# A change to a kernel

A Trainium2 kernel in Tile for eight cores. Each change is traced through the code before it is run; then its result is given, and at the end why.

## The inputs

From the reference program:

~~~python
D_MODEL = 1024
BATCH = 1
SEQ = 1024
DEPTH = 1
CHUNK = 64
N_META = 16
EPS = 1e-6
ATT_HEADS = 8
ATT_KV_HEADS = 2
ATT_HEAD_DIM = 64
WINDOW = 128
WINDOW_CHUNKS = WINDOW // CHUNK
GLA_HEADS = 4
GLA_DK = 64
GLA_DV = 128
GLA_GATE_RANK = 16
GLA_GATE_TEMP = 16.0
D_FF = 2816
ATT_Q = ATT_HEADS * ATT_HEAD_DIM
ATT_KV = ATT_KV_HEADS * ATT_HEAD_DIM
GLA_QK = GLA_HEADS * GLA_DK
GLA_V = GLA_HEADS * GLA_DV
SPLITS = (ATT_Q, ATT_KV, ATT_KV, GLA_QK, GLA_QK, GLA_V, GLA_V, GLA_GATE_RANK, D_MODEL, D_MODEL)
D_IN = ATT_Q + 2 * ATT_KV + 2 * GLA_QK + 2 * GLA_V + GLA_GATE_RANK + 2 * D_MODEL
kernel_name = "hybrid_swa_sink_alibi_gla_macaron_meta"
_drawn_inputs = setup_float32
def setup_float32(seed: int = 0) -> dict:
    key = jax.random.key(0)
    ks = jax.random.split(key, 24)
    f32 = jnp.float32
    def nrm(k, shape, scale):
        return jax.random.normal(k, shape, f32) * scale
    def gain(k, shape):
        return 1.0 + 0.02 * jax.random.normal(k, shape, f32)
    return {
        "x": nrm(ks[0], (BATCH, SEQ, D_MODEL), 1.0),
        "meta_tokens": nrm(ks[1], (N_META, D_MODEL), 1.0),
        "ffn1_norm": gain(ks[2], (DEPTH, D_MODEL)),
        "ffn1_w_gate": nrm(ks[3], (DEPTH, D_MODEL, D_FF), D_MODEL ** -0.5),
        "ffn1_w_up": nrm(ks[4], (DEPTH, D_MODEL, D_FF), D_MODEL ** -0.5),
        "ffn1_w_down": nrm(ks[5], (DEPTH, D_FF, D_MODEL), D_FF ** -0.5),
        "mix_norm": gain(ks[6], (DEPTH, D_MODEL)),
        "w_in": nrm(ks[7], (DEPTH, D_MODEL, D_IN), D_MODEL ** -0.5),
        "gla_gate_w": nrm(ks[8], (DEPTH, GLA_GATE_RANK, GLA_QK), GLA_GATE_RANK ** -0.5),
        "gla_gate_b": nrm(ks[9], (DEPTH, GLA_QK), 0.1),
        "gla_out_norm": gain(ks[10], (DEPTH, GLA_DV)),
        "att_sinks": nrm(ks[11], (DEPTH, ATT_HEADS), 1.0),
        "w_branch_att": nrm(ks[12], (DEPTH, ATT_Q, D_MODEL), ATT_Q ** -0.5),
        "w_branch_gla": nrm(ks[13], (DEPTH, GLA_V, D_MODEL), GLA_V ** -0.5),
        "w_out": nrm(ks[14], (DEPTH, D_MODEL, D_MODEL), D_MODEL ** -0.5),
        "ffn2_norm": gain(ks[15], (DEPTH, D_MODEL)),
        "ffn2_w_gate": nrm(ks[16], (DEPTH, D_MODEL, D_FF), D_MODEL ** -0.5),
        "ffn2_w_up": nrm(ks[17], (DEPTH, D_MODEL, D_FF), D_MODEL ** -0.5),
        "ffn2_w_down": nrm(ks[18], (DEPTH, D_FF, D_MODEL), D_FF ** -0.5),
        "final_norm": gain(ks[19], (D_MODEL,)),
    }
def setup_float32(seed=0):
    import zlib
    import numpy as np
    out = dict(_drawn_inputs(seed))
    spreads = {}
    factors = {'ffn1_norm': 5.711,
     'mix_norm': 4.098,
     'gla_gate_b': 3.993,
     'gla_out_norm': 8.0,
     'att_sinks': 64.0,
     'ffn2_norm': 20.742,
     'final_norm': 8.045}
    for name, (base, spread) in spreads.items():
        noise = np.random.default_rng([zlib.crc32(name.encode()), seed]).standard_normal(out[name].shape)
        drawn = base * np.exp(spread * noise) if base else spread * noise
        out[name] = __import__('jax').numpy.asarray(drawn.astype(out[name].dtype))
    for name, factor in factors.items():
        out[name] = (out[name] * factor).astype(out[name].dtype)
    return out
def setup_inputs():
    return {k: jnp.asarray(v).astype(jnp.bfloat16) for k, v in setup_float32(0).items()}
~~~

## The kernel

This version passes the check below. Parts that the changes do not touch are left out, as marked.

~~~python
import numpy as np
from concourse import bass, mybir
from concourse.libnrt import (
    PhysicalAddress,
    get_dma_mask_from_physical,
    logical_to_physical_core_id,
)
F32 = mybir.dt.float32
BF16 = mybir.dt.bfloat16
F32R = mybir.dt.float32r
AF = mybir.ActivationFunctionType
ALU = mybir.AluOpType
ET = mybir.EngineType
EPS = 1e-6
NEG = -1.0e30
DEPTH = 3
def input_shard_spec():
    return {
        "x": (None, ("core_a", "core_b"), None),
        "meta_tokens": (("core_a", "core_b"), None),
        "ffn1_w_gate": (None, None, "hbm"),
        "ffn1_w_up": (None, None, "hbm"),
        "ffn1_w_down": (None, "hbm", None),
        "ffn2_w_gate": (None, None, "hbm"),
        "ffn2_w_up": (None, None, "hbm"),
        "ffn2_w_down": (None, "hbm", None),
    }
def _target(arm, rank):
    lg = arm.logical - arm.logical % 8 + rank
    ph = logical_to_physical_core_id(lg, arm.node_id_4, trn_type="TRN2")
    pa = PhysicalAddress.from_phys(ph)
    return pa, get_dma_mask_from_physical(arm.pa.phys, ph)
def _mask_between(arm, src, dst):
    base = arm.logical - arm.logical % 8
    s = logical_to_physical_core_id(base + src, arm.node_id_4, trn_type="TRN2")
    d = logical_to_physical_core_id(base + dst, arm.node_id_4, trn_type="TRN2")
    return get_dma_mask_from_physical(s, d)
def _bits(mask):
    return bin(mask).count("1")
def kernel(tc, ins, outs):
    nc = tc.nc
    out = outs[0]
    PE, ACT, DVE, POOL, SP = nc.tensor, nc.scalar, nc.vector, nc.gpsimd, nc.sync
# ... lines 44 to 58 left out
    for r in range(8):
        rk[r, :, 0] = NEG if r == 0 else 0.0
        rk[r, :, 1:8] = (np.arange(7) < r).astype(np.float32)[None, :]
        rk[r, :, 24 + r % 2] = 1.0
# ... lines 63 to 67 left out
    with pool_w as W, pool_a as A, pool_p as P, tc.manual_schedule():
        def sb(shape, dt, tag, bufs=1):
            return A.tile(shape, dt, tag=tag, name=tag, bufs=bufs)
        def ps():
            return P.tile([128, 512], F32, tag="mm", name="mm", bufs=6)
        def pt():
            return P.tile([128, 8, 128], BF16, tag="tr", name="tr", bufs=2)
        bulk = []
        def after(inst, other):
            tc.add_manual_dep(
                inst, other.name,
                mybir.DependencyInfo(mybir.DependencyClass.Sync, mybir.DependencyReason.DATA), reason="pace the weight stream",
            )
        marks = {}
        def wload(dst, src, depth=DEPTH):
            d = SP.dma_start(out=dst, in_=src)
            if len(bulk) >= depth:
                after(d.ins, bulk[-depth])
            bulk.append(d.ins)
        x = ins["x"]
        wg = W.tile([128, 8, 1408], BF16, tag="wg", name="wg1")
        wu = W.tile([128, 8, 1408], BF16, tag="wu", name="wu1")
        wd = W.tile([128, 11, 1024], BF16, tag="wd", name="wd1")
        def wview(n):
            return tuple(ins[f"ffn{n}_w_{w}"][0].rearrange("(k p) n -> p k n", p=128) for w in ("gate", "up", "down"))
# ... lines 93 to 101 left out
        ACT.preload_act_table_set("silu_and_others")
        SP.dma_start(out=identt[:], in_=id_d[:, :])
        SP.dma_start(out=xin[:, 1, :], in_=x[0, 128:256, :])
        POOL.dma_start(out=g1row[:], in_=ins["ffn1_norm"][0].rearrange("(k p) -> k p", p=128))
        POOL.dma_start(out=metai[:], in_=ins["meta_tokens"][:, :])
        for w_, d_ in ((wg, g_d), (wu, u_d)):
            for k in (0, 4):
                SP.dma_start(out=w_[:, k : k + 4, 0:256], in_=d_[:, k : k + 4, 0:256])
        pid_s = SP.partition_id()
        SP.dma_start(out=rkt[:], in_=rk_d[bass.ds(pid_s, 1), :, :].rearrange("o p f -> (o p) f"))
        pid_v = DVE.partition_id()
        own_c = bass.ds((pid_v % 2) * 128, 128)
# ... lines 114 to 122 left out
        def wt(shape, tag, name):
            return W.tile(shape, BF16, tag=tag, name=name)
        sect = ((1792, 2320), (512, 1280), (1280, 1792), (0, 512), (2320, 3344), (3344, 4368))
        wis = [wt([128, 8, b - a], "wi%d" % i, "wi%d" % i) for i, (a, b) in enumerate(sect)]
        def wi(k, c0, c1):
            for t, (a, b) in zip(wis, sect):
                if a <= c0 and c1 <= b:
                    return t[:, k, c0 - a : c1 - a]
            raise ValueError((c0, c1))
# ... lines 132 to 134 left out
        for a, b in ((0, 3), (3, 6), (6, 9), (9, 11)):
            wload(wd[:, a:b, :], d_d[:, a:b, :])
        SP.dma_start(out=cstt[:], in_=cst_d[:, :])
        gatew = sb([17, 256], BF16, "gatew")
        SP.dma_start(out=gatew[0:16, :], in_=ins["gla_gate_w"][0])
        SP.dma_start(out=gatew[16:17, :], in_=ins["gla_gate_b"][:, :])
        sinkt = sb([128, 8], BF16, "sinkt")
        SP.dma_start(out=sinkt[:], in_=ins["att_sinks"][0].partition_broadcast(128))
        goutt = sb([128, 128], BF16, "goutt")
        SP.dma_start(out=goutt[:], in_=ins["gla_out_norm"][0].partition_broadcast(128))
        gft = sb([128, 512], BF16, "gft")
        gft4 = sb([128, 256], BF16, "gft4")
# ... lines 147 to 159 left out
        def extra(t, a, k):
            return t[:, 8192 + a : 8192 + a + k * 128].rearrange("p (k n) -> p k n", k=k)
# ... lines 162 to 192 left out
        for c in range(4):
            SP.dma_start(out=gft4[c * 32 : c * 32 + 32, :], in_=ins["final_norm"][c * 256 : c * 256 + 256].partition_broadcast(32))
        for c in range(2):
            SP.dma_start(out=gft[c * 64 : c * 64 + 64, :], in_=ins["final_norm"][c * 512 : c * 512 + 512].partition_broadcast(64))
        rcv1 = sb([128, 8, 128], BF16, "rcv1")
        evm = sb([128, 8, 32], BF16, "evm")
# ... lines 199 to 202 left out
        rb2 = sb([128, 2, 128], F32, "rb2")
        cc_guard = tc.collective(
            replica_groups=[list(range(8))],
            shared_outs=[rcv1[:], evm[:], kvp[:], every[:], xg2[:], rb2[:]],
            sems=8,
        )
        with cc_guard as cc:
            sem = list(cc.sems)
            def pair_send(pieces, wait=True):
                for arm in tc.SwitchCoreId([ET.Pool], n=256):
                    me = arm.logical % 8
                    pa, mask_ = _target(arm, me ^ 1)
                    for dst, src, s in pieces:
                        cc.remote_dma(dst, src, remote_sem=s, pid=pa.pnc, routing_id=pa.rid, dma_engine_mask=mask_)
                for dst, src, s in pieces if wait else ():
                    cc.wait_inc(s, 16, acquire=[dst])
            def ring_send(dst, src, s):
                for arm in tc.SwitchCoreId([ET.Pool], n=256):
                    me = arm.logical % 8
                    pa, mask_ = _target(arm, (me + 1) % 8)
                    cc.remote_dma(dst, src, remote_sem=s, pid=pa.pnc, routing_id=pa.rid, dma_engine_mask=mask_)
                    cc.wait_inc(s, _bits(_mask_between(arm, (me + 7) % 8, me)), acquire=[dst])
            ones_b = sb([128, 128], BF16, "ones_b")
            POOL.memset(ones_b[:], 1.0)
# ... lines 227 to 232 left out
            def powrs(dst, src, n, width):
                t = sb(list(src.shape), F32, "powt", bufs=2)
                POOL.tensor_scalar(out=t[:], in0=src, scalar1=1.0 / n, scalar2=EPS, op0=ALU.mult, op1=ALU.add)
                POOL.tensor_tensor(out=dst, in0=t[:], in1=mhalf[0 : src.shape[0], 0:width], op=ALU.pow)
# ... lines 237 to 239 left out
            def bcast(dst, col, n):
                dg = sb([128, 128], F32R, "diag", bufs=2) if n == 128 else sb([16, 16], F32R, "diagm")
                DVE.tensor_scalar(out=dg[0:n, 0:n], in0=ident[0:n, 0:n], scalar1=col, scalar2=None, op0=ALU.mult)
                PE.matmul(dst, ones_f[0:n, :], dg[0:n, 0:n], start=True, stop=True)
# ... lines 244 to 247 left out
            def bc(col, n):
                return col.unsqueeze(2).to_broadcast([128, 4, n])
            def ptm(name):
                return P.tile([128, 8, 128], BF16, tag="mm", name=name, bufs=6)
# ... lines 252 to 256 left out
            for t, a in ((0, 0), (0, 1), (1, 0), (2, 0), (1, 1)):
                for i in range(4 if t < 2 else 8):
                    k = a * 4 + i
                    if t == 2:
                        PE.transpose(pxm[:, k // 2, k % 2 * 4 : k % 2 * 4 + 4], metai[:, k * 128 : (k + 1) * 128], ident[0:4, 0:4])
                    else:
                        PE.transpose(px[t][a][:, i, :], xin[:, t, k * 128 : (k + 1) * 128], ident)
            pxmv = pxm[:, 0:4, 0:8].rearrange("p a (b n) -> p a b n", b=2)
            gmv = gcol[:, 0:8].rearrange("p (a b) -> p a b", b=2).unsqueeze(3).to_broadcast([128, 4, 2, 4])
            xgm = xg[:, :, 256:260].rearrange("p (a b) n -> p a b n", b=2)
            def xg_out(t, a):
                ks = slice(a * 4, a * 4 + 4)
                DVE.tensor_tensor(out=xg[:, ks, t * 128 : t * 128 + 128], in0=px[t][a][:, 0:4], in1=bc(gcol[:, ks], 128), op=ALU.mult)
# ... lines 270 to 283 left out
            def h1_part(t, a):
                ks = slice(a * 4, a * 4 + 4)
                if t == 1:
                    DVE.tensor_scalar(out=h1[:, ks, 0:128], in0=px[1][a][:, 0:4], scalar1=rkt[:, 25:26], scalar2=None, op0=ALU.mult)
                else:
                    DVE.scalar_tensor_tensor(
                        out=h1[:, ks, 0:128], in0=px[0][a][:, 0:4], scalar=rkt[:, 24:25], in1=h1[:, ks, 0:128], op0=ALU.mult, op1=ALU.add,
                    )
# ... lines 292 to 294 left out
            def ffn_mm(p, wgu, i, f, rhs_of, c0, c1):
                for k in range(8):
                    PE.matmul(p[:, c0:c1], wgu(i, k, f), rhs_of(k), start=(k == 0), stop=(k == 7))
            def ffn_act(pg, pu, n, r, hdst):
                tg = sb([128, 272], F32, "sc", bufs=3)
                DVE.tensor_tensor(out=tg[:, 0:n], in0=pg[:, 0:n], in1=r, op=ALU.mult)
                sg = sb([128, 272], BF16, "sg", bufs=2)
                ACT.activation(out=sg[:, 0:n], in_=tg[:, 0:n], func=AF.Silu)
                su = sb([128, 272], BF16, "su", bufs=2)
                DVE.scalar_tensor_tensor(out=su[:, 0:n], in0=pu[:, 0:n], scalar=0.5, in1=r, op0=ALU.mult, op1=ALU.mult)
                for dst, c in hdst:
                    DVE.tensor_tensor(out=dst, in0=su[:, c], in1=sg[:, c], op=ALU.mult)
            def h_dst(f):
                return [(hT[:, f, 0:128], own_c), (hT[:, f, 128:256], par_c), (hT[:, f, 256:260], slice(256, 260))]
            w1 = lambda i, k, f: (wg, wu)[i][:, k, f * 128 : (f + 1) * 128]
            first = []
            for f in range(11):
                pg, pu = ps(), ps()
                ffn_mm(pg, w1, 0, f, lambda k: xg[:, k, :], 0, 260)
                ffn_mm(pu, w1, 1, f, lambda k: xg[:, k, :], 0, 260)
                if f == 0:
                    first = [(pg, pu)]
# ... lines 317 to 344 left out
            def down_mm(m, fs):
                for f in fs:
                    PE.matmul(pd[m][:, 0:132], wd[:, f, m * 128 : (m + 1) * 128], hT[:, f, 128:260], start=(f == 0), stop=(f == 10))
            for m in range(8):
# ... lines 349 to 352 left out
                elif m > 1:
                    pd.append(ps())
                down_mm(m, range(10 if m < 2 else 0, 11))
                p_ = pd[m]
                gate_i = ACT.activation(out=snd1[:, m, :], in_=p_[:, 0:128], func=AF.Copy)
                add_i = DVE.tensor_tensor(out=sndm[:, m, :], in0=p_[:, 128:132], in1=h1[:, m, 128:132], op=ALU.add)
                DVE.scalar_tensor_tensor(out=bias[:, m, :], in0=dist_t, scalar=-(2.0 ** -(m + 1)), in1=msk[:], op0=ALU.mult, op1=ALU.add)
                if m == 3:
                    pair_send([(rcv1[:, 0:4, :], snd1[:, 0:4, :], sem[0])])
            pair_send([(rcv1[:, 4:8, :], snd1[:, 4:8, :], sem[1])], False)
            cc.remote_dma_broadcast_einops(evm[:], sndm[:].rearrange("p k i -> p (k i)"), remote_sem=sem[7], repeat="R p f -> S p R f")
            cc.wait_inc(sem[1], 16, acquire=[rcv1[:, 4:8, :]])
            u = sb([128, 8, 144], BF16, "u")
            sq = sb([128, 8, 144], BF16, "sq")
            after(bulk[marks["wi2"]], add_i.ins)
            DVE.tensor_tensor(out=h1[:, 0:4, 0:128], in0=h1[:, 0:4, 0:128], in1=rcv1[:, 0:4, :], op=ALU.add)
            POOL.tensor_tensor(out=h1[:, 4:8, 0:128], in0=h1[:, 4:8, 0:128], in1=rcv1[:, 4:8, :], op=ALU.add)
            cc.wait_inc(sem[7], 16, acquire=[evm[:]])
            evmv = evm[:].rearrange("p (r s) (k i) -> p s k r i", s=2, k=8)
            POOL.tensor_tensor(out=h1[:, :, 128:144].rearrange("p k (r i) -> p k r i", i=4), in0=evmv[:, 0], in1=evmv[:, 1], op=ALU.add)
            def u_out(m):
                DVE.tensor_scalar(out=u[:, m, 0:128], in0=h1[:, m, 0:128], scalar1=gcol[:, 8 + m : 9 + m], scalar2=None, op0=ALU.mult)
# ... lines 375 to 388 left out
            def pst():
                return P.tile([128, 512], F32, tag="tr", name="trf", bufs=2)
            def sumsq(sq, n):
                p_ = pst()
                for k in range(8):
                    PE.matmul(p_[:, 0:1], sq[:, k, 0:128], ones_b[:, 0:1], start=(k == 0), stop=(k == 7))
                if n > 128:
                    for k in range(8):
                        PE.matmul(p_[0 : n - 128, 1:2], sq[:, k, 128:n], ones_b[:, 0:1], start=(k == 0), stop=(k == 7))
                return p_
            def rstd_cols(p_, n):
                w = 2 if n > 128 else 1
                c = sb([128, 2], F32, "ncol", bufs=2)
                POOL.memset(c[:], 1.0)
                DVE.tensor_copy(out=c[:, 0:1], in_=p_[:, 0:1])
                if n > 128:
                    DVE.tensor_copy(out=c[0 : n - 128, 1:2], in_=p_[0 : n - 128, 1:2])
                powrs(c[:, 0:w], c[:, 0:w], 1024, w)
                return c
            def rstd_rows(c, n):
                p_ = pst()
                bcast(p_[:, 0:128], c[:, 0:1], 128)
                if n > 128:
                    bcast(p_[:, 128:n], c[0 : n - 128, 1:2], n - 128)
                return p_
            def proj_fm(dst, cols, n0, n1):
                for k in range(8):
                    PE.matmul(dst, cols(k), u[:, k, n0:n1], start=(k == 0), stop=(k == 7))
            def proj_tm(dst, c0, c1, t0, t1):
                for k in range(8):
                    PE.matmul(dst, u[:, k, t0:t1], wi(k, c0, c1), start=(k == 0), stop=(k == 7))
            def wcols(c0, c1):
                return lambda k: wi(k, c0, c1)
            pga = ps()
            proj_tm(pga[:, 144:272], 640, 768, 0, 128)
# ... lines 424 to 437 left out
            def rbx(k, n=128):
                return rb[:, 0:n].unsqueeze(1).to_broadcast([128, k, n])
            paq = [ps(), ps()]
            def aq_mm(i):
                for j in range(2):
                    proj_fm(paq[i][:, j * 128 : j * 128 + 128], wcols(i * 256 + j * 128, i * 256 + j * 128 + 128), 0, 128)
# ... lines 444 to 449 left out
            after(bulk[marks["wi5"]], gate_i.ins)
            ring_send(kvp[:], kvo[:], sem[5])
            pz = ps()
            pzv = pz[:, 0:288].rearrange("p (b n) -> p b n", b=2)
# ... lines 454 to 458 left out
            def aq_out(i):
                DVE.scalar_tensor_tensor(
                    out=aq[:, 2 * i : 2 * i + 2, :], in0=paq[i][:, 0:256].rearrange("p (a n) -> p a n", a=2), scalar=0.125, in1=rbx(2),
                    op0=ALU.mult, op1=ALU.mult,
                )
# ... lines 464 to 500 left out
            def kcat_own(g):
                for t in range(2):
                    DVE.tensor_tensor(
                        out=kcat[t * 64 : t * 64 + 64, g, 128:272], in0=pk[g * 64 : g * 64 + 64, 0:144],
                        in1=rb[g * 64 : g * 64 + 64, :], op=ALU.mult,
                    )
# ... lines 507 to 515 left out
            def gq_mm(b):
                proj_fm(pgq[:, b * 128 : (b + 1) * 128], wcols(768 + b * 128, 896 + b * 128), 0, 128)
# ... lines 518 to 551 left out
            def score_mm(h, alloc=ps):
                rows = slice((h % 2) * 64, (h % 2) * 64 + 64)
                p_ = alloc()
                PE.matmul(p_[:, 0:272], aq[rows, h // 2, :], kcat[rows, h // 4, :], start=True, stop=True)
                return p_
            def score_out(h, p_):
                sc = sb([128, 272], F32, "sc", bufs=3)
                DVE.tensor_tensor_reduce(
                    out=sc[:], in0=p_[:, 0:272], in1=bias[:, h, :], scale=-1.0, scalar=nsink[:, h : h + 1],
                    op0=ALU.add, op1=ALU.min, accum_out=nmx[:, h : h + 1],
                )
                ACT.activation(out=pb[:, h, :], in_=sc[:], func=AF.Exp, scale=-1.0, bias=nmx[:, h : h + 1], accum_out=sm_[:, h : h + 1])
# ... lines 564 to 592 left out
            POOL.memset(ball[:], 0.0)
            cc.remote_dma_broadcast_einops(every[:], mine[:], remote_sem=sem[2], repeat="R p f -> S p R f")
            cc.wait_inc(sem[2], 16, acquire=[every[:]])
            after(bulk[marks["wb"] + 1], gate_i.ins)
            ps2, ps3 = score_mm(2, pst), score_mm(3, pst)
# ... lines 598 to 600 left out
            def gr_mm(ks):
                for k in ks:
                    PE.matmul(pgr[:], u[:, k, 0:128], wi(k, 1792, 2304), start=(k == 0), stop=(k == 7), skip_group_check=True)
            gr_mm(range(4))
            ps4, ps5 = score_mm(4, lambda: p45[0]), score_mm(5, lambda: p45[1])
            for h, p_ in ((2, ps2), (3, ps3), (4, ps4), (5, ps5)):
                score_out(h, p_)
# ... lines 608 to 622 left out
            def att_out(par):
                DVE.tensor_tensor(
                    out=att.rearrange("p (b t) n -> p t b n", t=2)[:, par], in0=pat[par][:, 0:256].rearrange("p (b n) -> p b n", b=2),
                    in1=caus_t.unsqueeze(1).to_broadcast([128, 2, 128]), op=ALU.mult,
                )
# ... lines 628 to 641 left out
            for h in range(8):
                if h in (5, 7):
                    ACT.activation(out=pb[:, h, :], in_=pb[:, h, :], func=AF.Copy, scale=rsm[:, h : h + 1])
                else:
                    DVE.tensor_scalar(out=pb[:, h, :], in0=pb[:, h, :], scalar1=rsm[:, h : h + 1], scalar2=None, op0=ALU.mult)
            ACT.activation(out=tgr[:], in_=pgr[:], func=AF.Tanh, scale=rch[:])
            def gates_mm(q4, p_=None, blocks=range(4)):
                p_ = p_ or ps()
                for i in blocks:
                    c0 = 2320 + (q4 * 4 + i) * 128
                    proj_fm(p_[:, i * 128 : (i + 1) * 128], wcols(c0, c0 + 128), 0, 128)
                return p_
            def gates_out(q4, p_):
                gz = sb([128, 4, 128], BF16, "sc", bufs=3)
                DVE.tensor_tensor(out=gz[:], in0=p_[:].rearrange("p (a n) -> p a n", a=4), in1=rbx(4), op=ALU.mult)
                def tanh():
                    ACT.activation(out=gts[:, q4 * 4 : q4 * 4 + 4, :], in_=gz[:], func=AF.Tanh, scale=0.5)
                return tanh
            pg0 = gates_mm(0)
            pg1 = gates_mm(1)
            DVE.tensor_tensor(out=wgt[:, :, 1:8], in0=wgt[:, :, 1:8], in1=wmask, op=ALU.mult)
            DVE.scalar_tensor_tensor(out=sgr[:], in0=tgr[:], scalar=1.0, in1=pgr[:], op0=ALU.add, op1=ALU.mult)
            S = sm
            spt = sb([128, 2, 128], F32, "sq")
            Sp, St = spt[:, 0, :], spt[:, 1, :]
            NP = 3
            mc = sb([128, 8, 16], BF16, "um")
            POOL.tensor_copy(out=mc[:], in_=pb[:, :, 256:272])
            def e_(j, b):
                return every[:, j, b * 128 : (b + 1) * 128]
            def w_(j, b):
                return wgt[:, b, j + 1 : j + 2]
            for j in range(NP):
                POOL.tensor_scalar(out=St if j else Sp, in0=e_(j, 1), scalar1=w_(j, 1), scalar2=None, op0=ALU.mult)
                if j:
                    POOL.tensor_tensor(out=Sp, in0=Sp, in1=St, op=ALU.add)
            for b in range(2):
                for h in range(2):
                    rows = slice(h * 64, h * 64 + 64)
                    r = 4 * b + 2 * h
                    DVE.tensor_scalar(
                        out=S[rows, b, :].rearrange("p (a v) -> p a v", a=2), in0=every[rows, r : r + 2, 260:324],
                        scalar1=wgt[rows, b, 0:1], scalar2=None, op0=ALU.mult,
                    )
            for j in range(7):
                for b in range(2):
                    if b == 0 or j >= NP:
                        DVE.scalar_tensor_tensor(out=S[:, b, :], in0=e_(j, b), scalar=w_(j, b), in1=S[:, b, :], op0=ALU.mult, op1=ALU.add)
            DVE.tensor_tensor(out=S[:, 1, :], in0=S[:, 1, :], in1=Sp, op=ALU.add)
            for b in range(2):
                DVE.scalar_tensor_tensor(
                    out=sst[:, 1, b, :], in0=S[:, b, :], scalar=eb[:, b, 63:64], in1=kv0[:, b, :], op0=ALU.mult, op1=ALU.add,
                )
            pTm = sb([128, 128], BF16, "pTm")
            pTp = [pt(), pt()]
            for s in range(2):
                for h in range(8):
                    PE.transpose(pTp[s][:, h, :], pb[:, h, s * 128 : (s + 1) * 128], ident)
            ACT.activation(out=pT[:, 0], in_=pTp[0][:], func=AF.Copy)
            ACT.activation(out=pT[:, 1], in_=pTp[1][:], func=AF.Copy)
            pg2 = gates_mm(2)
            pmt = pt()
            PE.transpose(pmt[:, 0, :], mc[:].rearrange("p h m -> p (h m)"), ident)
            ACT.activation(out=pTm[:], in_=pmt[:, 0, :], func=AF.Copy)
            po = pst()
            for g in range(2):
                hs = slice(4 * g, 4 * g + 4)
                o_ = po[g * 64 : g * 64 + 64, :]
                PE.matmul(o_, kvp[:, 128 + g * 64 : 192 + g * 64], pT[:, 0, hs, :].rearrange("p h n -> p (h n)"), start=True, stop=False, skip_group_check=True)
                PE.matmul(o_, kvo[:, 128 + g * 64 : 192 + g * 64], pT[:, 1, hs, :].rearrange("p h n -> p (h n)"), start=False, stop=False, skip_group_check=True)
                for j in range(4):
                    PE.matmul(o_[:, j * 128 : (j + 1) * 128], mavm[:, g * 4 + j, :], pTm[:], start=False, stop=(j == 3), skip_group_check=True)
            ACT.activation(out=ya.rearrange("p j n -> p (j n)"), in_=po[:], func=AF.Copy)
            tanh0 = gates_out(0, pg0)
            ACT.activation(out=sst[:, 0], in_=S[:], func=AF.Copy)
            tanh1 = gates_out(1, pg1)
            pg3 = gates_mm(3, None, (0, 1))
            POOL.tensor_tensor(
                out=sgr[:].rearrange("p (h v) -> p h v", h=4), in0=sgr[:].rearrange("p (h v) -> p h v", h=4),
                in1=gch[:].unsqueeze(1).to_broadcast([128, 4, 128]), op=ALU.mult,
            )
            h1g = sb([128, 8, 128], F32, "t4")
            POOL.tensor_tensor(out=h1g[:], in0=h1[:, :, 0:128], in1=gcol[:, 16:24].unsqueeze(2).to_broadcast([128, 8, 128]), op=ALU.mult)
            mixed = sb([128, 8, 128], BF16, "t10")
            def branch(w, y, half, g0, dst):
                p_ = ps()
                for i in range(4):
                    m = half * 4 + i
                    for k in range(4):
                        PE.matmul(p_[:, i * 128 : (i + 1) * 128], w[:, k, m * 128 : (m + 1) * 128], y[:, k, :], start=(k == 0), stop=(k == 3))
                def out_():
                    g_ = gts[:, g0 + half * 4 : g0 + half * 4 + 4, :].rearrange("p a n -> p (a n)")
                    DVE.scalar_tensor_tensor(out=dst, in0=g_, scalar=1.0, in1=p_[:], op0=ALU.add, op1=ALU.mult)
                return out_
            bra = [sb([128, 512], BF16, "kcat"), sb([128, 512], BF16, "t1")]
            gss = sb([128, 4], F32, "gss")
            grs = sb([128, 4], F32, "grs")
            pos = [ps(), ps()]
            for c in range(2):
                for b in range(2):
                    for h in range(2):
                        rows = slice(h * 64, h * 64 + 64)
                        PE.matmul(
                            pos[h][c * 64 : (c + 1) * 64, b * 128 : (b + 1) * 128], qe[rows, b, c * 64 : (c + 1) * 64], sst[rows, c, b, :],
                            start=(b == 0), stop=False, skip_group_check=True,
                        )
            for h in range(2):
                for b in range(2):
                    PE.matmul(
                        pos[h][:, b * 128 : (b + 1) * 128], att[:, 2 * b + h, :], gv[:, (2 * b + h) * 128 : (2 * b + h + 1) * 128],
                        start=False, stop=True, skip_group_check=True,
                    )
            for h in range(2):
                for b in range(2):
                    junk2 = sb([128, 128], BF16, "su", bufs=2)
                    ACT.activation(out=junk2[:], in_=pos[h][:, b * 128 : (b + 1) * 128], func=AF.Square, accum_out=gss[:, 2 * b + h : 2 * b + h + 1])
            powrs(grs[:], gss[:], 128, 4)
            for h in range(4):
                DVE.tensor_tensor(
                    out=og[:, h, :], in0=pos[h % 2][:, (h // 2) * 128 : (h // 2 + 1) * 128], in1=sgr[:, h * 128 : (h + 1) * 128], op=ALU.mult,
                )
            tanh0()
            tanh2 = gates_out(2, pg2)
            br0 = branch(wba, ya, 0, 0, bra[0][:])
            br1 = branch(wba, ya, 1, 0, bra[1][:])
            dgo = sb([128, 4, 128], BF16, "az")
            for h in range(4):
                if h % 2:
                    ACT.activation(out=dgo[:, h, :], in_=ident, func=AF.Copy, scale=grs[:, h : h + 1])
                else:
                    DVE.tensor_scalar(out=dgo[:, h, :], in0=ident, scalar1=grs[:, h : h + 1], scalar2=None, op0=ALU.mult)
            tanh1()
            br0()
            gates_mm(3, pg3, (2,))
            pog = [pst(), pst()]
            for h in range(4):
                PE.matmul(pog[h // 2][:, h % 2 * 128 : h % 2 * 128 + 128], og[:, h, :], dgo[:, h, :], start=True, stop=True)
            gates_mm(3, pg3, (3,))
            DVE.tensor_copy(out=yb[:, 0:2], in_=pog[0][:, 0:256].rearrange("p (h n) -> p h n", h=2))
            ACT.activation(out=yb[:, 2:4], in_=pog[1][:, 0:256].rearrange("p (h n) -> p h n", h=2), func=AF.Copy)
            br1()
            tanh2()
            gates_out(3, pg3)()
            pB = [ps(), ps()]
            def branch_b(half):
                for i in range(4):
                    m = half * 4 + i
                    for k in range(4):
                        PE.matmul(pB[half][:, i * 128 : (i + 1) * 128], wbg[:, k, m * 128 : (m + 1) * 128], yb[:, k, :], start=(k == 0), stop=(k == 3))
            def mix(qr):
                t2 = sb([128, 256], BF16, "sg", bufs=2)
                g_ = gts[:, 8 + qr * 2 : 10 + qr * 2, :].rearrange("p a n -> p (a n)")
                cs = slice(qr % 2 * 256, qr % 2 * 256 + 256)
                DVE.scalar_tensor_tensor(out=t2[:], in0=g_, scalar=1.0, in1=pB[qr // 2][:, cs], op0=ALU.add, op1=ALU.mult)
                DVE.tensor_tensor(out=mixed[:, qr * 2 : qr * 2 + 2, :].rearrange("p a n -> p (a n)"), in0=bra[qr // 2][:, cs], in1=t2[:], op=ALU.add)
            branch_b(0)
            branch_b(1)
            for qr in range(4):
                mix(qr)
            h2b = sb([128, 8, 128], BF16, "t8")
            sq2 = sb([128, 8, 144], BF16, "sq")
            pw = [ps() for i in range(4)] + [pst() for i in range(2)]
            def wo_mm(m, ks):
                for k in ks:
                    PE.matmul(pw[m][:, 0:128], wo[:, k, m * 128 : (m + 1) * 128], mixed[:, k, :], start=(k == 0), stop=(k == 7))
            def h2_out(m):
                g_ = DVE.scalar_tensor_tensor(out=h2b[:, m, :], in0=pw[m][:, 0:128], scalar=0.5, in1=h1[:, m, 0:128], op0=ALU.mult, op1=ALU.add)
                ACT.activation(out=sq2[:, m, 0:128], in_=h2b[:, m, :], func=AF.Square)
                return g_
            for ks in (range(2), range(2, 4)):
                for m in range(6):
                    wo_mm(m, ks)
            for m in range(8):
                if m >= 6:
                    pw.append(ps())
                wo_mm(m, range(4, 8) if m < 6 else range(8))
                gate_i = DVE.scalar_tensor_tensor(out=xg2[:, 0, m, :], in0=pw[m][:, 0:128], scalar=hgc[:, m : m + 1], in1=h1g[:, m, :], op0=ALU.mult, op1=ALU.add)
                if m == 5:
                    h2_out(0)
                    h2_out(1)
            after(bulk[marks["w2_3"] + 1], gate_i.ins)
            pair_send([(xg2[:, 1, a : a + 4, :], xg2[:, 0, a : a + 4, :], sem[3 + a // 4]) for a in (0, 4)])
            for m in range(2, 8):
                h2_out(m)
            ACT.preload_act_table_set("silu_and_others")
            wf2 = lambda i, k, f: w2[f][0][:, k, i, w2[f][1] * 128 : (w2[f][1] + 1) * 128]
            own = lambda k: xg2[:, 0, k, :]
            par_ = lambda k: xg2[:, 1, k, :]
            both = lambda k: xg2[:, :, k, :]
            first = []
            def f2_mm(f, rhs_of, c0, splits=(range(8),), parts=(0, 1)):
                for ks in splits:
                    for i, p_ in [(i, first[f][i]) for i in parts]:
                        for k in ks:
                            PE.matmul(p_[:, c0 : c0 + 128], wf2(i, k, f), rhs_of(k), start=(k == 0), stop=(k == 7))
            for f in range(3):
                first.append((ps(), ps()))
                f2_mm(f, own, 0, (range(7), range(7, 8)) if f == 0 else (range(8),))
                if f == 1:
                    c2 = rstd_cols(sumsq(sq2, 128), 128)
            f2_mm(0, par_, 128, parts=(0,))
            f2_mm(0, par_, 128, (range(3),), parts=(1,))
            p_ = rstd_rows(c2, 128)
            f2_mm(0, par_, 128, (range(3, 8),), parts=(1,))
            gate_i = DVE.tensor_copy(out=rb2[:, 0, :], in_=p_[:, 0:128])
            after(bulk[marks["w2_5"]], gate_i.ins)
            pair_send([(rb2[:, 1, :], rb2[:, 0, :], sem[6])])
        rcv2 = W.tile([128, 1024], BF16, tag="wi0", name="rcv2")
        fin = W.tile([128, 8, 1024], BF16, tag="wi5", name="fin")
        POOL.memset(fin[:, 1:8, :], 0.0)
        fsrc = sb([128, 1024], BF16, "t9")
        with tc.collective(replica_groups=[list(range(8))], shared_outs=[rcv2[:], fin[:]], sems=8) as cc:
            sem = list(cc.sems)
            hT2 = sb([128, 11, 256], BF16, "hT")
            rb2v = rb2[:].rearrange("p a n -> p (a n)")
            for f in range(11):
                if f < 3:
                    pg, pu = first[f]
                    if f > 0:
                        f2_mm(f, par_, 128)
                else:
                    pg, pu = ps(), ps()
                    ffn_mm(pg, wf2, 0, f, both, 0, 256)
                    ffn_mm(pu, wf2, 1, f, both, 0, 256)
                ffn_act(pg, pu, 256, rb2v, [(hT2[:, f, :], slice(0, 256))])
            fold = sb([128, 128], F32, "ones_f")
            POOL.tensor_tensor(
                out=fold[:].rearrange("p (a n) -> p a n", a=2), in0=ident[:, 0:64].unsqueeze(1).to_broadcast([128, 2, 64]),
                in1=ident[:, 64:128].unsqueeze(1).to_broadcast([128, 2, 64]), op=ALU.add,
            )
            fold4 = sb([128, 128], F32, "diag", bufs=2)
            POOL.tensor_tensor(
                out=fold4[:].rearrange("p (a n) -> p a n", a=4), in0=fold[:, 0:32].unsqueeze(1).to_broadcast([128, 4, 32]),
                in1=fold[:, 32:64].unsqueeze(1).to_broadcast([128, 4, 32]), op=ALU.add,
            )
            groups = ((0, 64, 0), (64, 32, 512), (96, 32, 768))
            def down2(base, g, last, mid=None, at=0):
                t0, nt, o = groups[g]
                w = nt * 8
                p_ = ps()
                for f in range(11):
                    if mid and f == at:
                        mid()
                    for c in range(128 // nt):
                        PE.matmul(
                            p_[c * nt : c * nt + nt, 0:w], hT2[:, f, base + t0 : base + t0 + nt], wd2[:, f, c * w : c * w + w],
                            start=(f == 0), stop=(last and f == 10), skip_group_check=True,
                        )
                return p_
            snd2 = sb([128, 1024], BF16, "t10")
            def send(g, mid=None, at=0):
                t0, nt, o = groups[g]
                p_ = down2(128, g, True, mid, at)
                cs = slice(o, o + nt * 8)
                ACT.activation(out=snd2[:, cs], in_=p_[:, 0 : nt * 8], func=AF.Copy)
                return (rcv2[:, cs], snd2[:, cs], sem[g])
            pair_send([send(0), send(1)])
            ACT.preload_act_table_set("natural_log_exp_and_others")
            yg = sb([128, 1024], F32, "t4")
            yss = sb([128, 3], F32, "yss")
            yrs = sb([128, 3], F32, "yrs")
            junk3 = sb([128, 512], BF16, "zb")
            def own_group(g, mid=None, at=0):
                t0, nt, o = groups[g]
                w = nt * 8
                p_ = down2(0, g, False, mid, at)
                for k in range(nt // 16):
                    for c in range(128 // nt):
                        PE.matmul(
                            p_[c * nt : c * nt + nt, k * 128 : k * 128 + 128], h2b[:, c * (nt // 16) + k, t0 : t0 + nt], ident,
                            start=False, stop=False, skip_group_check=True,
                        )
                PE.matmul(p_[:, 0:w], ident, rcv2[:, o : o + w], start=False, stop=True, skip_group_check=True)
                ACT.activation(out=junk3[:, 0:w], in_=p_[:, 0:w], func=AF.Square, accum_out=yss[:, g : g + 1])
                DVE.tensor_tensor(out=yg[:, o : o + w], in0=p_[:, 0:w], in1=gft[:] if nt == 64 else gft4[:], op=ALU.mult)
            def norm(g):
                t0, nt, o = groups[g]
                w = nt * 8
                pf = pst()
                PE.matmul(pf[:, 0:1], (fold if nt == 64 else fold4)[:], yss[:, g : g + 1], start=True, stop=True)
                r = yrs[:, g : g + 1]
                ACT.activation(out=r, in_=pf[:, 0:1], func=AF.Ln, scale=1.0 / 1024, bias=eps1[:])
                ACT.activation(out=r, in_=r, func=AF.Exp, scale=-0.5)
                for a in range(o, o + w, 256):
                    lo, hi = slice(a, a + 96), slice(a + 96, a + 256)
                    ACT.activation(out=fsrc[:, lo], in_=yg[:, lo], func=AF.Copy, scale=r)
                    n_ = DVE.tensor_scalar(out=fsrc[:, hi], in0=yg[:, hi], scalar1=r, scalar2=None, op0=ALU.mult)
                return n_
            def arrivals(arm):
                return sum(_bits(_mask_between(arm, r_, 0)) for r_ in range(1, 8))
            def gather_first(piece):
                dst, src, s_ = piece
                pieces = ((0, 256, sem[3]), (256, 512, sem[6]))
                for arm in tc.SwitchCoreId([ET.Pool], n=256):
                    me = arm.logical % 8
                    if me != 0:
                        pa, mask_ = _target(arm, 0)
                        for a, b, s in pieces:
                            cc.remote_dma(fin[:, me, a:b], fsrc[:, a:b], remote_sem=s, local_sem=sem[7], pid=pa.pnc, routing_id=pa.rid, dma_engine_mask=mask_)
                    pa, mask_ = _target(arm, me ^ 1)
                    cc.remote_dma(dst, src, remote_sem=s_, pid=pa.pnc, routing_id=pa.rid, dma_engine_mask=mask_)
                    cc.wait_inc(s_, 16, acquire=[dst])
                    if me == 0:
                        for a, b, s in pieces:
                            cc.wait_inc(s, arrivals(arm), acquire=[fin[:, 1:8, a:b]])
                    else:
                        cc.wait_inc(sem[7], 2 * _bits(_mask_between(arm, me, 0)), acquire_for_writing=[fsrc[:, 0:512]])
            def gather(g):
                t0, nt, o = groups[g]
                a, b, s = o, o + nt * 8, sem[3 + g]
                for arm in tc.SwitchCoreId([ET.Pool], n=256):
                    me = arm.logical % 8
                    if me == 0:
                        cc.wait_inc(s, arrivals(arm), acquire=[fin[:, 1:8, a:b]])
                    else:
                        pa, mask_ = _target(arm, 0)
                        cc.remote_dma(fin[:, me, a:b], fsrc[:, a:b], remote_sem=s, local_sem=sem[7] if g == 1 else None, pid=pa.pnc, routing_id=pa.rid, dma_engine_mask=mask_)
                        if g == 2:
                            cc.wait_inc(sem[7], _bits(mask_), acquire_for_writing=[fsrc[:, 512:768]], block_collective=True)
            def store_own(eng, g):
                t0, nt, o = groups[g]
                n = 128 // nt
                eng.dma_start(out=out[0, t0 : t0 + nt, :].rearrange("t (c d) -> c t d", c=n), in_=fsrc[:, o : o + nt * 8])
            def store(eng, g, c, a, b):
                t0, nt, o = groups[g]
                cols = slice(c * nt * 8 + a - o, c * nt * 8 + b - o)
                o_ = out[0, 128:1024, cols].rearrange("(r t) d -> t r d", t=128)[t0 : t0 + nt]
                return eng.dma_start(out=o_, in_=fin[c * nt : c * nt + nt, 1:8, a:b])
            own_group(0)
            piece = send(2, lambda: norm(0), 9)
            gather_first(piece)
            own_group(1)
            own_group(2, lambda: norm(1), 8)
            gather(1)
            norm_i = norm(2)
            with tc.If(pid_s == 0):
                store_own(SP, 0)
                for a in (0, 256):
                    for c in range(2):
                        store(SP, 0, c, a, a + 256)
                for c in range(4):
                    store(SP, 1, c, 512, 768)
            gather(2)
            store_own(POOL, 1)
            store_own(POOL, 2)
            for c in range(4):
                store((SP, ACT)[c % 2], 2, c, 768, 1024)
~~~

## The check

Each version is built for the chip and then run in the instruction-level simulator with its race detector on. The run must end, and the outputs must be finite and agree with the reference within bounds. A version can fail by a data race, a semaphore race, a deadlock, NaN or inf, wrong values, a read of memory that it has not written, or a refusal by the build. The simulator fills memory that was never written with NaN and refuses most reads of bytes that still belong to an earlier tile. Tile gives a tile its slot at its first write; tiles of one tag take their slots in the order in which the code first writes them, while other ready work may be reordered; a deadlock over slots is found when the kernel is built. The race detector takes semaphore waits and drains, with what follows from them, as order. Queue order serves between TensorE's matmuls and transposes, except in the row-tile case below; on another engine it does not order a compute instruction's write after an earlier compute instruction's read, whatever the distance. It also counts as data races, when nothing orders them, two engines on one PSUM bank and 32-partition quadrant, reads included; two matmuls from different row tiles of one tiling mode into one bank and quadrant; and two Pool instructions in which different Q7 cores both read or both write the same 16 partitions, the cores being counted from each operand's start partition. A wait on an engine's compute instruction covers its earlier compute instructions. Most reads of SBUF or PSUM bytes last written under another tensor's name are refused, padding included.

## Change 1, to the kernel above

~~~diff
--- before.py
+++ after.py
@@ -849,8 +849,9 @@
         rcv2 = W.tile([128, 1024], BF16, tag="wi0", name="rcv2")
         fin = W.tile([128, 8, 1024], BF16, tag="wi5", name="fin")
         POOL.memset(fin[:, 1:8, :], 0.0)
+        fin_d = nc.dram_tensor("fin_d", [8, 32, 1024], BF16)
         fsrc = sb([128, 1024], BF16, "t9")
-        with tc.collective(replica_groups=[list(range(8))], shared_outs=[rcv2[:], fin[:]], sems=8) as cc:
+        with tc.collective(replica_groups=[list(range(8))], shared_outs=[rcv2[:], fin[:], fin_d[:, :, :]], sems=8) as cc:
             sem = list(cc.sems)
             hT2 = sb([128, 11, 256], BF16, "hT")
             rb2v = rb2[:].rearrange("p a n -> p (a n)")
@@ -949,13 +950,14 @@
             def gather(g):
                 t0, nt, o = groups[g]
                 a, b, s = o, o + nt * 8, sem[3 + g]
+                into = lambda r: fin_d[r].rearrange("t (c d) -> c t d", c=4) if g == 2 else fin[:, r, a:b]
                 for arm in tc.SwitchCoreId([ET.Pool], n=256):
                     me = arm.logical % 8
                     if me == 0:
-                        cc.wait_inc(s, arrivals(arm), acquire=[fin[:, 1:8, a:b]])
+                        cc.wait_inc(s, arrivals(arm), acquire=[fin_d[1:8, :, :] if g == 2 else fin[:, 1:8, a:b]])
                     else:
                         pa, mask_ = _target(arm, 0)
-                        cc.remote_dma(fin[:, me, a:b], fsrc[:, a:b], remote_sem=s, local_sem=sem[7] if g == 1 else None, pid=pa.pnc, routing_id=pa.rid, dma_engine_mask=mask_)
+                        cc.remote_dma(into(me), fsrc[:, a:b], remote_sem=s, local_sem=sem[7] if g == 1 else None, pid=pa.pnc, routing_id=pa.rid, dma_engine_mask=mask_)
                         if g == 2:
                             cc.wait_inc(sem[7], _bits(mask_), acquire_for_writing=[fsrc[:, 512:768]], block_collective=True)
             def store_own(eng, g):
@@ -974,6 +976,7 @@
             own_group(2, lambda: norm(1), 8)
             gather(1)
             norm_i = norm(2)
+            gather(2)
             with tc.If(pid_s == 0):
                 store_own(SP, 0)
                 for a in (0, 256):
@@ -981,8 +984,6 @@
                         store(SP, 0, c, a, a + 256)
                 for c in range(4):
                     store(SP, 1, c, 512, 768)
-            gather(2)
+                SP.dma_start(out=out[0, 128:1024, :].rearrange("(r t) d -> r t d", t=128)[:, 96:128, :], in_=fin_d[1:8, :, :])
             store_own(POOL, 1)
             store_own(POOL, 2)
-            for c in range(4):
-                store((SP, ACT)[c % 2], 2, c, 768, 1024)
~~~

### Trace

1. The hunks in order.
- Hunk 1 adds DRAM tensor `fin_d`, [8, 32, 1024] BF16, and lists `fin_d[:, :, :]` in the second collective's `shared_outs`. `sems=8` is unchanged.
- Hunk 2 adds `into(r)` to `gather`. For g = 2 the remote destination becomes a view of `fin_d[r]` and core 0 acquires `fin_d[1:8, :, :]`. For g = 1 they remain `fin[:, r, a:b]` and `fin[:, 1:8, a:b]`.
- Hunk 3 places `gather(2)` ahead of `tc.If(pid_s == 0)`.
- Hunk 4 replaces four SP/ACT stores of group 2, run on every core, by one SP DMA from `fin_d` to `out` inside the `If`.

2. Do the sender's shapes agree? `groups[2] = (96, 32, 768)`, so a = 768, b = 1024 and the source is `fsrc[:, 768:1024]`, 128 x 256 = 32768 elements. `fin_d[r]` is [32, 1024], and `"t (c d) -> c t d", c=4` gives [4, 32, 256], also 32768. The innermost runs are 256 elements, 512 bytes, contiguous on both sides. The [4, 32, 256] against [128, 256] pairing has the same element order as `store_own` for nt = 32, though that one uses `dma_start`. The SBUF side keeps its partitions in dim 0, and only the DRAM side is blocked.

3. Does each element land in its token's place? In `down2`, partition `c * nt + t` holds token 96 + t and columns `c * 256` to `c * 256 + 255`. Source partition 0 goes to t = 0, columns 0:256. Partition 45 is c = 1, t = 13, columns 256:512. Partition 127 is c = 3, t = 31, columns 768:1024. `fin_d[r]` is therefore the plain token-by-feature block.

4. The final copy: `out[0, 128:1024, :]` split by `t=128` has r of 7, and `[:, 96:128, :]` gives [7, 32, 1024], equal to `fin_d[1:8]`. Index 0 (core 1) fills rows 224 to 255, index 3 (core 4) rows 608 to 639, and index 6 (core 7) rows 992 to 1023. Those are the rows the removed stores filled. Core 0's own rows 96 to 127 still come from `store_own(POOL, 2)`.

5. Is anything read unwritten? Senders have `me` from 1 to 7 and each fills its whole row block; the reader takes 1:8 only. `fin_d[0]` is never read. On the other cores nobody reads `fin_d`, because the copy sits inside the `If`. The bytes `fin[:, 1:8, 768:1024]` now hold only the memset and have no reader.

6. Does the arrival count change with a DRAM destination? Core 0 waits on `sem[5]` for `arrivals(arm)`, the sum of mask bits over seven senders. The outer dim of the destination is 4 instead of 128, which could lower the engine count for data. The Trainium skill's DMA page says that on the software path all 16 engines post an increment whatever the shape; these DMAs are issued from Pool, under a mask. How a masked remote DMA counts is not stated there. Nothing printed makes the count depend on the destination's shape. `sem[5]` has no other user in this collective: `pair_send` uses 0 and 1, `gather_first` uses 2, 3, 6 and 7, and `gather(1)` uses 4 and 7.

7. Could the SP copy pass the arrivals? The acquire names `fin_d[1:8, :, :]` and precedes the copy in program order, since `gather(2)` was moved up; the copy names the same tensor. The acquire is recorded as the producer on Pool, and Tile adds the wait for SP. Left below the `If`, it would have been too late.

8. Can the move form a cycle? Core 0's Pool waits in `gather(2)` for the peers. A peer's send needs its own `norm(2)`; its following wait on `sem[7]` is met by its own g = 1 send. No peer waits for core 0's SP. On core 0, SP's group 0 and 1 stores need earlier Pool waits, and Pool does not wait on SP before `gather(2)`. No cycle closes.

9. Does `acquire_for_writing=[fsrc[:, 512:768]]` collide with the moved block? The SP reader `store_own(SP, 0)` takes `fsrc[:, 0:512]`, which is disjoint. `store_own(POOL, 1)` follows the acquire, as before. The removed ACT stores carried no wait needed elsewhere.

10. Is a remote write into HBM legal? The Trainium skill's page on debugging hangs counts remote DMAs into HBM among remote writes, so the chip has them. Whether the builder takes a plain DRAM tensor as a shared output cannot be read from the printed lines. No crossbar transpose is printed beside it.

11. Weighing: indices, counts, order and progress all close. The riskiest new access is SP's read of `fin_d[1:8]`, closed by the `acquire=[fin_d[1:8, :, :] ...]` now ahead of it. The remaining doubt is a builder refusal of the remote DRAM destination. The forecast is a pass, held moderately.

Verdict before the run: it passes the check (chance of passing: 57 in 100).

### Result

The version passed the check.

## Why change 1 passed

A near version produced NaN or inf:

~~~text
concourse.bass_interp.WorkerFailure: Worker process crashed during simulation: 2 (exit code 1), 6 (exit code 1)
Worker 2 raised bass_rust.NonfiniteError: fin_d has 229376 nan elements, 100%
(The other workers' errors are in this exception's `raised`, and on stderr.)
~~~

From that version to this one:

~~~diff
--- before.py
+++ after.py
@@ -977,4 +977,5 @@
             gather(1)
             norm_i = norm(2)
+            gather(2)
             with tc.If(pid_s == 0):
                 store_own(SP, 0)
@@ -984,6 +985,5 @@
                 for c in range(4):
                     store(SP, 1, c, 512, 768)
-            gather(2)
+                SP.dma_start(out=out[0, 128:1024, :].rearrange("(r t) d -> r t d", t=128)[:, 96:128, :], in_=fin_d[1:8, :, :])
             store_own(POOL, 1)
             store_own(POOL, 2)
-            SP.dma_start(out=out[0, 128:1024, :].rearrange("(r t) d -> r t d", t=128)[:, 96:128, :], in_=fin_d[1:8, :, :])
~~~

Only core 0 receives into `fin_d`: in `gather`, the `else` arm sends `into(me)` to `_target(arm, 0)`, and nothing printed fills `fin_d` on cores 1 to 7. The easiest break is therefore a read of `fin_d` on those cores.

The line that keeps this right is `with tc.If(pid_s == 0)`, with the `SP.dma_start(... in_=fin_d[1:8, :, :])` inside it. In the near version the same copy stood last, outside the `If`, on every core. Workers 2 and 6 crashed, and worker 2 reported 229376 NaN elements, 100%. That is 7 x 32 x 1024, the whole of `fin_d[1:8]`, never written there. The rule comes from the check: never-written memory holds NaN.

The kernel before change 1 also ran its group 2 stores on every core. They read `fin`, which `POOL.memset(fin[:, 1:8, :], 0.0)` had filled; `fin_d` has no such fill.

Bringing the copy into the `If` also calls for `gather(2)` above it, so that `acquire=[fin_d[1:8, :, :] ...]` is declared before the read. `wait_inc` by default holds no engine; the later read of the acquired buffer waits for the count. A copy inside the `If` with `gather(2)` left below is not run.

On a chip. No chip run of this version is shown, and a pass in the simulator leaves that open.

The trace in hindsight. The forecast was right, and step 5 decided it: "On the other cores nobody reads `fin_d`, because the copy sits inside the `If`". Step 11 nevertheless named the acquire as the line closing the riskiest access; the near version's message points to the `If`.

On step 7's "recorded as the producer on Pool": the declaration executes nothing by default, and SP's read waits for the count itself.

Step 8 is false in "Core 0's Pool waits in `gather(2)`" and "need earlier Pool waits". Core 0's arm has no `block_collective`, so Pool is not held there; the stores wait for the counts. No cycle follows either way.

Steps 6 and 10 left two doubts open; the pass settles both for the build and simulator: the DRAM shared output is accepted and the arrival count agrees.

To carry over. When a receive buffer moves from a zero-filled SBUF tile to a new DRAM tensor that only one core's peers fill, check that each read runs only on that core and comes after the acquire that names the tensor.
